# A change to a kernel

A Trainium2 kernel in raw Bass. Each change is traced through the code before it is run; then its result is given, and at the end why.

## The inputs

From the reference program:

~~~python
D_MODEL = 1024
BATCH = 1
SEQ = 1024
DEPTH = 2
N_A = DEPTH // 2
N_B = DEPTH - N_A
N_HEADS = 16
HEAD_DIM = D_MODEL // N_HEADS
CONV_WIDTH = 3
D_FF = ((8 * D_MODEL // 3 + 255) // 256) * 256
DILATED_GROUPS = ((128, 1), (512, 4), (2048, 16))
BLOCK = 128
EPS = 1e-6
kernel_name = "yoco_shortconv_dilated_alibi_trunk"
_drawn_inputs = setup_inputs
def setup_inputs(seed: int = 0) -> dict:
    key = jax.random.key(seed)
    ks = jax.random.split(key, 12)
    f32 = jnp.float32
    nrm = lambda k, shape, fan_in: jax.random.normal(k, shape, f32) * (fan_in ** -0.5)
    return {
        "x": jax.random.normal(ks[0], (BATCH, SEQ, D_MODEL), f32),
        "norm_g": 1.0 + 0.05 * jax.random.normal(ks[1], (DEPTH, 4, D_MODEL), f32),
        "conv_in_w": nrm(ks[2], (N_A, D_MODEL, 3 * D_MODEL), D_MODEL),
        "conv_w": nrm(ks[3], (N_A, CONV_WIDTH, D_MODEL), CONV_WIDTH),
        "conv_out_w": nrm(ks[4], (N_A, D_MODEL, D_MODEL), D_MODEL),
        "kv_norm_g": 1.0 + 0.05 * jax.random.normal(ks[5], (D_MODEL,), f32),
        "kv_w": nrm(ks[6], (D_MODEL, 2 * D_MODEL), D_MODEL),
        "q_w": nrm(ks[7], (N_B, D_MODEL, D_MODEL), D_MODEL),
        "o_w": nrm(ks[8], (N_B, D_MODEL, D_MODEL), D_MODEL),
        "ffn_in_w": nrm(ks[9], (DEPTH, D_MODEL, 2 * D_FF), D_MODEL),
        "ffn_out_w": nrm(ks[10], (DEPTH, D_FF, D_MODEL), D_FF),
    }
def setup_inputs(seed=0):
    import zlib
    import numpy as np
    out = dict(_drawn_inputs(seed))
    spreads = {}
    factors = {}
    for name, (base, spread) in spreads.items():
        noise = np.random.default_rng([zlib.crc32(name.encode()), seed]).standard_normal(out[name].shape)
        drawn = base * np.exp(spread * noise) if base else spread * noise
        out[name] = __import__('jax').numpy.asarray(drawn.astype(out[name].dtype))
    for name, factor in factors.items():
        out[name] = (out[name] * factor).astype(out[name].dtype)
    return out
~~~

## The kernel

This version passes the check below. Parts that the changes do not touch are left out, as marked.

~~~python
from contextlib import ExitStack
import numpy as np
import concourse.bass as bass
from concourse import mybir
F32 = mybir.dt.float32
F32R = mybir.dt.float32r
BF16 = mybir.dt.bfloat16
F16 = mybir.dt.float16
I32 = mybir.dt.int32
ALU = mybir.AluOpType
ACT = mybir.ActivationFunctionType
P = 128
HALF = 512
# ... lines 14 to 45 left out
        self.at = {pm: q for q, pm in enumerate(rounds)}
        self.last = {p: max(q for q, pm in enumerate(rounds) if pm[0] == p) for p in range(7)}
# ... lines 48 to 92 left out
        self.sem = sem
# ... lines 94 to 98 left out
    def at(self, phase, count):
        return self.sem, count + self.start[phase]
def trunk(nc, x, norm_g, conv_in_w, conv_w, conv_out_w, kv_norm_g, kv_w, q_w, o_w,
          ffn_in_w, ffn_out_w, out):
    _, SEQ, D = x.shape
# ... lines 104 to 107 left out
    HT = TT // 2
    HD = 64
    PAIRS = D // P
    STEPS = 2 * TT
    CHUNK = KT * P
    LEADS = 2 * 3 + HT
# ... lines 114 to 123 left out
    with ExitStack() as ctx:
        sem = lambda name: ctx.enter_context(nc.semaphore(name))
        keep = lambda name, shape, dt=F32: ctx.enter_context(nc.sbuf_tensor(name, [P, *shape], dt))
        ident = keep("ident", [P])
# ... lines 128 to 139 left out
        rden = keep("rden", [2])
# ... lines 141 to 144 left out
        def at(kb, name, shape, dt=F32):
            return nc.alloc_sbuf_tensor_at(name, [P, *shape], dt, offset=base + int(kb * KB))
# ... lines 147 to 150 left out
        x_lo = at(80, "x_lo", [KT, SEQ], F32R)
        y_hi = at(0, "y_hi", [KT, SEQ], F32R)
        y_lo_end = at(32, "y_lo_end", [KT // 2, SEQ], F32R)
# ... lines 154 to 165 left out
        y_lo_start = at(152, "y_lo_start", [KT // 2, SEQ], F32R)
# ... lines 167 to 179 left out
        u = at(204, "u", [SEQ + 2])
# ... lines 181 to 185 left out
        hid = at(204, "hid", [2, SEQ])
        hid_mix = [at(212 + 2 * i, f"hid_mix{i}", [HALF]) for i in range(2)]
        g_post = at(216, "g_post", [D])
        att = {"pt": at(8, "pt", [2, 2, SEQ], F32R),
               "v_split": [at((40, 168)[i], f"v_split{i}", [TT, 2, P], F32R) for i in range(2)],
               "k_stack": at(24, "k_stack", [2, 2, SEQ], F32R),
               "k_parts": at(152, "k_parts", [2, SEQ], F32R),
# ... lines 193 to 200 stand in the diff
        def w_split(n):
            if n < chunk0["attn"]:
# ... lines 203 to 219 left out
        psum = ctx.enter_context(nc.psum_tensor("banks", [P, 8, HALF], F32))
        bank = lambda b: psum[:, b, :]
        two_banks = lambda b: psum[:, b:b + 2, :].rearrange("p a c -> p (a c)")
# ... lines 223 to 234 left out
        spilled, stored = sem("spilled"), sem("stored")
        k_stacked = [sem(f"k_stacked{e}") for e in range(2)]
        q_stacked = [sem(f"q_stacked{e}") for e in range(2)]
        def signal(name, **per_phase):
            return Signal(sem(name), per_phase)
# ... lines 240 to 254 left out
        lead_turned = signal("lead_turned", attn=LEADS)
        v_turned = signal("v_turned", attn=2 * PAIRS)
# ... lines 257 to 263 stand in the diff
        mix_scaled = signal("mix_scaled", **with_left)
        down_hi = signal("down_hi", **of_down(2 * QN))
# ... lines 266 to 279 left out
        tc_hi_done = signal("tc_hi_done", norm1=3 * HT, norm3=3 * HT)
        lead_hi = signal("lead_hi", attn=LEADS)
        k_hi_done = signal("k_hi_done", attn=2 * PAIRS)
        q_hi_done = signal("q_hi_done", attn=2 * PAIRS)
        v_done = signal("v_done", attn=2 * PAIRS)
# ... lines 285 to 291 stand in the diff
        mix_first = signal("mix_first", conv_out=TT, oproj=TT)
        mix_done = signal("mix_done", conv_out=TT, oproj=TT, down0=TT, down1=TT)
# ... lines 294 to 323 left out
        lead_lo = signal("lead_lo", attn=LEADS)
        k_lo_done = signal("k_lo_done", attn=2 * PAIRS)
        q_lo_done = signal("q_lo_done", attn=2 * PAIRS)
# ... lines 327 to 335 stand in the diff
        c12_sum = signal("c12_sum", **of_down(HT))
        left_gained = signal("left_gained", **of_down(HT))
# ... lines 338 to 372 left out
        def place(s, last=False):
            if last and s >= 0:
                return 0, s // HT % 2, s % HT + HT * (s // TT)
            return s // STEPS, s % STEPS // TT, s % TT
        def apart(s, last):
# ... lines 378 to 419 left out
        def tile_finished(eng, ph, p, i):
            if i < HT - 1:
                eng.wait_ge(*down_tile.at(ph, (HT - 1) * plan.ends.index(p) + i + 1))
            else:
                eng.wait_ge(*down_done.at(ph, plan.last[p] + 1))
# ... lines 425 to 453 left out
        SCORE, PROB, OUT, TURN, PROJ = 0, 2, 4, 5, 6
# ... lines 455 to 465 left out
        def _(sp):
# ... lines 467 to 609 left out
            def stack_keys(r, e):
                moving, fixed = r
                sp.wait_ge(*k_lo_done.at("attn", moving * 2 + (2 * fixed + 2)))
# ... lines 613 to 617 left out
                for b in range(2):
                    sp.dma_start(att["k_stack"][b * HD:(b + 1) * HD, e].bitcast(F32),
                                 att["k_parts"][e * HD:(e + 1) * HD].bitcast(F32)).then_inc(k_stacked[e], 16)
            def stack_queries(r, h):
                moving, fixed = r
                cols = slice(h * HALF, (h + 1) * HALF)
                for e in range(2):
                    if e == 0:
                        sp.wait_ge(*q_lo_done.at("attn", moving * 2 + (2 * fixed + h + 1)))
# ... lines 627 to 636 left out
            def stack_first():
                for e in range(2):
                    sp.wait_ge(*k_lo_done.at("attn", 2))
                    for b in range(2):
                        sp.dma_start(att["k_stack"][b * HD:(b + 1) * HD, e].bitcast(F32),
                                     att["k_parts"][e * HD:(e + 1) * HD].bitcast(F32)).then_inc(k_stacked[e], 16)
                load_projection(5, 0)
                for h in range(2):
                    sp.wait_ge(*q_lo_done.at("attn", h + 1))
                    for e in range(2):
                        for b in range(2):
                            sp.dma_start(att["q_stack"][b * HD:(b + 1) * HD, e,
                                                        h * HALF:(h + 1) * HALF].bitcast(F32),
                                         att["q_parts"][e * HD:(e + 1) * HD, b].bitcast(F32)) \
# ... lines 651 to 678 left out
                sp.dma_start(out[0, t * P:(t + 1) * P, :], resid[:, t, :]).then_inc(stored, 16)
            sp.wait_ge(stored, 16 * TT)
# ... lines 681 to 687 stand in the diff
                passes = [(w, a, k) for w, a in ((0, x_hi), (0, x_lo), (1, x_hi))
                          for k in range(KT)]
                for i, (w, a, k) in enumerate(passes):
                    mm = pe.matmul(bank(out_bank), w_of[:, w, k * P:(k + 1) * P],
                                   a[:, k, h * HALF:(h + 1) * HALF],
                                   start=(i == 0), stop=(i == len(passes) - 1))
                    if i == len(passes) - 1:
                        mm.then_inc((chunk_done if h else half_done).sem, 1)
# ... lines 696 to 721 left out
            def turn_tile(ph, t, src):
# ... lines 723 to 726 left out
                for k in range(KT):
                    mm = pe.transpose(psum[:, b + k // 4, (k % 4) * P:(k % 4 + 1) * P],
                                      src[:, k, :], ident[:])
                mm.then_inc(xt_turned.sem, 1)
# ... lines 731 to 748 left out
            def turn_output(t):
                if t == HT:
                    pe.wait_ge(*o_done.at("attn", STEPS * (PAIRS - 1) + STEPS - HT + 1))
                    pe.wait_ge(*mix_first.at("oproj", HT - 1 + 1))
                else:
                    pe.wait_ge(*o_done.at("attn", STEPS * PAIRS))
# ... lines 755 to 757 left out
                for k in range(KT):
                    mm = pe.transpose(psum[:, b + k // 4, (k % 4) * P:(k % 4 + 1) * P],
                                      by_tile(resid[:, t, :])[:, k, :], ident[:])
                mm.then_inc(xt_turned.sem, 1)
            def turn_lead(j):
                t0, q, many = lead(j)
                if many == 1:
                    pe.wait_ge(*o_done.at("attn", STEPS * (PAIRS - 1) + HT + t0 + 1))
                pe.wait_ge(*lead_lo.at("attn", j))
                for t in range(many):
                    for k in range(2):
                        mm = pe.transpose(lead_banks(j)[:, t, k, :],
                                          by_tile(resid[:, t0 + t, :])[:, 2 * q + k, :], ident[:])
                mm.then_inc(lead_turned.sem, 1)
            token_rows = {"conv_out": (lambda k: y_hi[:, k], y_lo_rows),
                          "oproj": (lambda k: x_hi[:, k], lambda k: x_lo[:, k])}
            def tile_chunk(ph, norm_ph, c, t):
                half, q = c % KT // HT, c % HT
                last = q == HT - 1
# ... lines 777 to 784 left out
                elif q == 0 and ph == "oproj" and half:
                    pe.wait_ge(*(max_done if t < 2 else pl_done).at("attn", STEPS * PAIRS))
                elif ph == "oproj" and not half and t < HT:
                    pe.wait_ge(*lead_lo.at("attn", 7 + t if last else 3 * (t // 2) + q + 1))
                    if q == 0 and t < 2:
                        pe.wait_ge(*q_lo_done.at("attn", 2 * PAIRS - 1 + t))
# ... lines 791 to 794 left out
                for i, (a, w, k) in enumerate(passes):
                    mm = pe.matmul(bank(token_bank(ph, half, t)), a(2 * q + k)[:, t * P:(t + 1) * P],
# ... lines 797 to 799 left out
                if t % HT == HT - 1:
                    mm.then_inc(chunk_done.sem, 1)
                elif last:
                    mm.then_inc(tok_done.sem, 1)
# ... lines 804 to 839 left out
            def up_product(ph, norm_ph, n, p):
# ... lines 841 to 858 left out
                for i, (a, b, q) in enumerate(passes):
                    mm = pe.matmul(bank(b_out), up_split[:, p, a, q * P:(q + 1) * P],
                                   block(RIGHT_OF[p], b)[:, q, :],
                                   start=(i == 0), stop=(i == len(passes) - 1))
                mm.then_inc(up_done.sem, 1)
# ... lines 864 to 869 left out
            def down_layer(ph, norm_ph, turning):
                up = ph.replace("down", "up")
                NP = plan.pairs
# ... lines 873 to 889 left out
                def tile_product(q, i):
                    p, m = plan.product(q)
                    b_out = down_bank(p in (M5, M4, M7, M2), i)
                    first, last = (m == NP - 1, m == 0) if p == M6 else (m == 0, m == NP - 1)
# ... lines 894 to 897 left out
                    for j, (a, b) in enumerate(passes):
                        mm = pe.matmul(bank(b_out), side[:, a, 0, i * P:(i + 1) * P], side[:, b, 1, :],
                                       start=(p in (M3, M5, M1, M2) and first and j == 0),
                                       stop=(last and j == len(passes) - 1), skip_group_check=True)
                    if i == HT - 1 and q < QN - 2:
                        mm.then_inc(down_done.sem, 1)
                    elif i == HT - 1 and q == QN - 1:
                        mm.then_inc(down_done.sem, 2)
                    elif i < HT - 1 and last:
                        mm.then_inc(down_tile.sem, 1)
# ... lines 908 to 920 left out
            def project(r, i):
# ... lines 922 to 925 left out
                if i == 0:
# ... lines 927 to 929 left out
                    if pos == 0:
                        pe.wait_ge(*q_lo_done.at("attn", done - 1))
                    elif pos == 1:
                        pe.wait_ge(*q_lo_done.at("attn", done))
                    elif pos in (2, 4):
                        pe.wait_ge(*k_lo_done.at("attn", done + pos // 2))
                    else:
                        pe.wait_ge(*vv_lo.at("attn", done + pos // 2))
                n, k = i // KT, i % KT
                w, a = ((0, x_hi), (0, x_lo), (1, x_hi))[n]
                mm = pe.matmul(bank(PROJ + pos % 2), w_split(chunk0["attn"] + c)[:, w, k * P:(k + 1) * P],
                               a[:, k, h * HALF:(h + 1) * HALF],
                               start=(i == 0), stop=(i == PER_HALF - 1))
                if i == PER_HALF - 1:
                    mm.then_inc((chunk_done if h else half_done).sem, 1)
            def turn_values(r, h, b=PROJ + 1):
                moving, fixed = r
                before = moving * 2 + (2 * fixed + h)
                pe.wait_ge(*v_done.at("attn", before + 1))
                pe.wait_ge(*vv_lo.at("attn", before))
                for j in range(4):
                    mm = pe.transpose(psum[:, b, j * P:(j + 1) * P],
                                      att["v_t"][:, j * P:(j + 1) * P], ident[:])
                mm.then_inc(v_turned.sem, 1)
            def attend(a, s0, s1, filled, last=False):
                moving, fixed = a
                steps = moving * STEPS + fixed * STEPS
                def scores(s):
                    over, e, i = place(s, last)
                    pair = fixed + over
                    n_keys = (i + 1) * P
                    pe.wait_ge(*max_done.at("attn", steps + s - apart(s, last)))
                    if i % 4 == 0:
                        halves = moving * 2 + (2 * pair + 1 + i // 4)
                        pe.wait_ge(q_stacked[e], halves * 32)
                    if i == 0:
                        pe.wait_ge(k_stacked[e], moving * 32 + (pair + 1) * 32)
                    b = SCORE + apart(s, last)
                    for lo in range(0, n_keys, HALF):
                        hi = min(lo + HALF, n_keys)
                        for n in range(2):
                            mm = pe.matmul(psum[:, b + lo // HALF, 0:hi - lo],
                                           att["q_stack"][:, e, i * P:(i + 1) * P],
                                           att["k_stack"][:, e, n, lo:hi],
                                           start=(n == 0), stop=(n == 1))
                    mm.then_inc(s_done.sem, 1)
                def turn_probs(s):
                    _, _, i = place(s, last)
                    pe.wait_ge(*exp_done.at("attn", steps + (s + 1)))
                    b = PROB
                    pe.wait_ge(*pl_done.at("attn", steps + s))
                    if last and s == TT:
                        pe.wait_ge(*lead_lo.at("attn", 6))
                    for j in range(i + 1):
                        mm = pe.transpose(psum[:, b + j // 4, (j % 4) * P:(j % 4 + 1) * P],
                                          att["scores"][:, s % 2, j * P:(j + 1) * P], ident[:])
                    mm.then_inc(p_turned.sem, 1)
                def outputs(s):
                    over, e, i = place(s, last)
# ... lines 989 to 1007 stand in the diff
                        tile_chunk("oproj", "norm3", c, t)
# ... lines 1009 to 1015 stand in the diff
                        turn_probs(s)
                        if s < LEADS:
# ... lines 1018 to 1029 stand in the diff
                    turn_output(HT + 1)
                    return
                for s in range(s0, s1):
# ... lines 1033 to 1035 left out
                    def fill(r0, r1):
                        for i in range(first + r0 * RUN, first + r1 * RUN):
                            project(nxt, i)
# ... lines 1039 to 1046 stand in the diff
                    fill(min(third, runs), min(2 * third, runs))
                    if s in TURNED_AT:
                        turn_values(nxt, TURNED_AT[s])
                    fill(min(2 * third, runs), runs)
            def project_first(pos, i):
                part, h = OPENING[pos]
                if i == 0:
                    if h == 0:
                        pe.wait_ge(*lo_ready.at("attn", part + 1))
                    if pos == 2:
                        pe.wait_ge(*xl_ready.at("norm2", TT))
                        pe.wait_ge(*k_lo_done.at("attn", 1))
                    elif pos == 3:
                        pe.wait_ge(*v_done.at("attn", 1))
                    elif pos == 4:
                        pe.wait_ge(*k_lo_done.at("attn", 2))
                    elif pos == 5:
                        pe.wait_ge(*q_lo_done.at("attn", 1))
                n, k = i // KT, i % KT
                w, a = ((0, x_hi), (0, x_lo), (1, x_hi))[n]
                mm = pe.matmul(bank(PROJ + pos % 2),
# ... lines 1068 to 1070 left out
                if i == PER_HALF - 1:
                    mm.then_inc((chunk_done if h else half_done).sem, 1)
            pe.wait_ge(*xl_ready.at("norm2", TT // 2))
            for i in range(6 * PER_HALF):
                if i in TURNS:
                    turn("norm2", TURNS[i])
                if i in (3 * PER_HALF + KT, 5 * PER_HALF + KT):
                    turn_values((0, 0), i // PER_HALF // 2 - 1, TURN)
# ... lines 1079 to 1081 left out
            for n in range(2):
                mm = pe.matmul(psum[:, SCORE, 0:P], att["q_stack"][:, 0, 0:P],
                               att["k_stack"][:, 0, n, 0:P], start=(n == 0), stop=(n == 1))
            mm.then_inc(s_done.sem, 1)
            attend((0, 0), 0, 2, STEPS)
            pe.wait_ge(*vv_lo.at("attn", 2))
# ... lines 1088 to 1094 left out
            down_layer("down1", "norm4", False)
        @program.scalar
        def _(act):
# ... lines 1098 to 1104 stand in the diff
                    return
                s = n % RAW_RING
                if chunk0["attn"] <= n < chunk0["oproj"] + 2:
                    act.wait_ge(w_scaled.sem, moving + (n - chunk0["attn"] + 1
                                                        + w_scaled.start["attn"]))
# ... lines 1110 to 1120 left out
                elif n == chunk0["oproj"] + KT - 1:
                    act.wait_ge(*pv_done.at("attn", STEPS * PAIRS))
# ... lines 1123 to 1126 left out
                act.copy(w_split(n)[:, 0, :], raw(n)).then_inc(hi_ready.sem, 1)
# ... lines 1128 to 1132 left out
            def high_part(ph, t):
                act.wait_ge(*xt_turned.at(ph, t + 1))
                act.copy(tile_of(x_hi, t), by_tile(two_banks(turn_bank(ph, t)))) \
                    .then_inc(xh_ready.sem, 1)
            def lead_high(j):
                act.wait_ge(*lead_turned.at("attn", j + 1))
                act.copy(lead_rows(x_hi, j), lead_banks(j)).then_inc(lead_hi.sem, 1)
            def output_high(t):
                act.wait_ge(*xt_turned.at("oturn", t - HT + 1))
                act.copy(tile_of(x_hi, t), by_tile(two_banks(turn_bank("oturn", t)))) \
# ... lines 1143 to 1149 left out
            def t3_high(ph, t):
                act.wait_ge(*t3_done.at(ph, t + 1))
                act.copy(in_block(T3_X, 0, t), in_rows(t3, t)).then_inc(t3_hi_done.sem, 1)
            def xr_high(ph, t):
                act.wait_ge(*xt_turned.at(ph, t + 1))
                act.copy(in_rows(xr, t), half_bank(turn_bank(ph, t))).then_inc(xr_done.sem, 1)
            def b22_high(ph, t):
                act.wait_ge(*xt_turned.at(ph, t + 1))
                act.copy(in_block(B22_X, 0, t), half_bank(turn_bank(ph, t) + 1)).then_inc(xh_ready.sem, 1)
# ... lines 1159 to 1163 left out
            def sums_high(ph, t, i):
# ... lines 1165 to 1167 left out
                act.copy(in_block(m, 0, t), src).then_inc(tc_hi_done.sem, 1)
# ... lines 1169 to 1174 left out
            def up_high(ph, k):
# ... lines 1176 to 1191 left out
                act.copy(up_split[:, p, 0, :], src).then_inc(up_hi.sem, 1)
# ... lines 1193 to 1320 left out
            def up_layer(ph, norm_ph, down):
# ... lines 1322 to 1324 left out
                for k in range(PRODUCTS * FT):
# ... lines 1326 to 1330 left out
                    if p == 1:
                        act.wait_ge(*up_done.at(ph, k + 1))
                        act.wait_ge(*hid1_done.at(ph, n))
                        act.copy(first_up[:], bank(up_bank(k))).then_inc(s1_done.sem, 1)
# ... lines 1335 to 1342 left out
            def down_layer(ph, norm_ph):
                pre = norm_ph == "norm2"
                def take_m3(i):
                    tile_finished(act, ph, M3, i)
                    act.copy(acc_half(HT + i, 1), bank(down_bank(False, i))).then_inc(m3_taken.sem, 1)
# ... lines 1348 to 1351 left out
                def take_m1(i):
# ... lines 1353 to 1355 left out
                    act.copy(acc_half(i, 0), bank(down_bank(False, i))).then_inc(m1_taken.sem, 1)
# ... lines 1357 to 1410 left out
            act.dma_start(x_spill.rearrange("t p d -> p t d"), resid[:]).then_inc(spilled, 16)
            def project(r, pos, order=ORDER):
# ... lines 1413 to 1418 left out
                if part == 0:
# ... lines 1420 to 1422 left out
                    act.copy(att["k_parts"][:, 0, cols], bank(b)) \
                        .then_inc(k_hi_done.sem, 1)
                elif part == 1:
                    act.wait_ge(*v_turned.at("attn", moving * 2 + (2 * fixed + h)))
                    act.copy(att["v_t"][:], bank(b)).then_inc(v_done.sem, 1)
                else:
# ... lines 1429 to 1431 left out
                    act.activation(att["q_parts"][:, 0], bank(b), ACT.Copy,
                                   scale=-float(HD) ** -0.5).then_inc(q_hi_done.sem, 1)
            def values_high(r, h, b=PROJ + 1):
                moving, fixed = r
                act.wait_ge(*v_turned.at("attn", moving * 2 + (2 * fixed + h + 1)))
                act.copy(att["v_split"][fixed % 2][:, 4 * h:4 * h + 4, :, 0:HD],
                         bank(b).rearrange("p (j e d) -> p j e d", e=2, d=HD)) \
                    .then_inc(vv_hi.sem, 1)
            def attend(a, s0, s1, filled, last=False):
                moving, fixed = a
                steps = moving * STEPS + fixed * STEPS
                chunk = lambda pair, c: prepare(chunk0["attn"] + 3 * (pair + 1) + 2 + c,
                                                moving if isinstance(moving, int) else moving * 3)
                def probs_high(s):
                    n = (place(s, last)[2] + 1) * P
                    act.wait_ge(*p_turned.at("attn", steps + (s + 1)))
# ... lines 1448 to 1470 stand in the diff
                        if s + 1 < STEPS:
                            exponentials(steps, s + 1, last)
                        if s == HT + 1:
                            act.dma_start(g_post[:, HALF:], row(norm_g[1, 1, HALF:])).then_inc(post_in, 16)
                        if LEADS - HT <= s < LEADS:
                            x_again(s - (LEADS - HT))
                        if s in TILE_TAKEN_AT:
                            if s == TT - 1:
                                for e in range(2):
                                    act.wait_ge(q_stacked[e], 64 * PAIRS)
# ... lines 1481 to 1489 stand in the diff
                    for t in range(HT, TT):
                        output_high(t)
                        x_again(t)
                    return
                for s in range(s0, s1):
# ... lines 1495 to 1505 stand in the diff
                    if s in TAKEN_AT:
                        project((moving, fixed + 1), TAKEN_AT.index(s))
            def exponentials(steps, s, last=False):
                n = (place(s, last)[2] + 1) * P
                act.wait_ge(*max_done.at("attn", steps + (s + 1)))
                act.wait_ge(*rden_done.at("attn", steps + (s - 1)))
                act.activation(att["scores"][:, s % 2, 0:n], att["scores"][:, s % 2, 0:n],
                               ACT.Exp, bias=neg_max[:, s % 2:s % 2 + 1], scale=-1.0,
                               accum_out=den[:, s % 2:s % 2 + 1]).then_inc(exp_done.sem, 1)
# ... lines 1515 to 1520 left out
            values_high((0, 0), 0, TURN)
            project((0, 0), 3, OPENING)
            project((0, 0), 4, OPENING)
            prepare(chunk0["attn"] + 4)
# ... lines 1525 to 1532 stand in the diff
            attend((0, PAIRS - 2), 2, STEPS, STEPS)
            attend((0, PAIRS - 1), 0, STEPS, 0, True)
# ... lines 1535 to 1538 left out
        def _(dve):
            grant(dve, lo_ready, u_done, tap_done, ymul_done, yl_done, mix_first, mix_done, x_new_right,
                  up_lo, u2_done, u3_done, c22_done, c21_done, c12_done, c11_done,
# ... lines 1542 to 1549 stand in the diff
                    return
                dve.wait_ge(hi_ready.sem, moving + (n + 1 + CREDIT))
                dve.tensor_tensor(w_split(n)[:, 1, :], raw(n), f32(w_split(n)[:, 0, :]), ALU.subtract) \
# ... lines 1553 to 1562 left out
            def lead_low(j):
                dve.wait_ge(*lead_hi.at("attn", j + 1))
                dve.tensor_tensor(lead_rows(x_lo, j), lead_banks(j), f32(lead_rows(x_hi, j)),
                                  ALU.subtract).then_inc(lead_lo.sem, 1)
# ... lines 1567 to 1617 left out
            def right_added(ph, t):
# ... lines 1619 to 1621 left out
                dve.scalar_tensor_tensor(out=x_tile, in0=right(mixed(ph, t)),
                                         scalar=rstd1[:, t:t + 1], in1=x_tile,
                                         op0=ALU.mult, op1=ALU.add).then_inc(x_new_right.sem, 1)
            def whole_added(ph, t):
# ... lines 1626 to 1631 left out
                dve.scalar_tensor_tensor(out=by_tile(resid[:, t, :]), in0=mixed(ph, t),
                                         scalar=rstd1[:, t:t + 1], in1=by_tile(resid[:, t, :]),
                                         op0=ALU.mult, op1=ALU.add).then_inc(x_new_right.sem, 1)
# ... lines 1635 to 1966 left out
            dist, neg_log, bias = att["dist"][:], att["neg_log"][:], att["bias"][:]
# ... lines 1968 to 2001 left out
            def project(r, pos, order=ORDER):
# ... lines 2003 to 2007 left out
                if part == 0:
                    dve.wait_ge(*k_hi_done.at("attn", count))
                    dve.tensor_tensor(att["k_parts"][:, 1, cols], bank(b),
                                      f32(att["k_parts"][:, 0, cols]), ALU.subtract) \
                       .then_inc(k_lo_done.sem, 1)
                elif part == 2:
                    dve.wait_ge(*q_hi_done.at("attn", count))
                    dve.scalar_tensor_tensor(out=att["q_parts"][:, 1], in0=bank(b),
# ... lines 2016 to 2018 left out
                       .then_inc(q_lo_done.sem, 1)
            def values_low(r, h, b=PROJ + 1):
                moving, fixed = r
                dve.wait_ge(*vv_hi.at("attn", moving * 2 + (2 * fixed + h + 1)))
                v = att["v_split"][fixed % 2][:, 4 * h:4 * h + 4]
                dve.tensor_tensor(v[:, :, :, HD:P],
                                  bank(b).rearrange("p (j e d) -> p j e d", e=2, d=HD),
                                  f32(v[:, :, :, 0:HD]), ALU.subtract).then_inc(vv_lo.sem, 1)
            def head_bias(moving, fixed, e, part):
                cols = slice((1 - part) * HALF, (2 - part) * HALF)
                dve.wait_ge(*slope_ready.at("attn", moving + (fixed + 1)))
                dve.scalar_tensor_tensor(out=bias[:, cols], in0=dist[:, cols], scalar=slope[:, e:e + 1],
                                         in1=neg_log[:, cols], op0=ALU.mult, op1=ALU.add) \
# ... lines 2032 to 2036 left out
            def last_bias(e, part, count):
                cols = slice((1 - part) * HALF, (2 - part) * HALF)
                dve.scalar_tensor_tensor(out=bias[:, cols], in0=dist[:, cols], scalar=slope[:, e:e + 1],
                                         in1=neg_log[:, cols], op0=ALU.mult, op1=ALU.add) \
                   .then_inc(bias_ready.sem, 1)
                dve.wait_ge(*bias_ready.at("attn", 4 * PAIRS - 2 + count))
            def negated_scores(steps, s, last=False):
                n = (place(s, last)[2] + 1) * P
                dve.wait_ge(*s_done.at("attn", steps + (s + 1)))
                dve.wait_ge(*p_turned.at("attn", steps + (s - 1)))
                dve.sem_inc(held, 1)
                dve.tensor_tensor_reduce(
                    out=att["scores"][:, s % 2, 0:n], in0=psum_row(SCORE + apart(s, last), n),
                    in1=att["bias"][:, SEQ - n:SEQ], scale=1.0, scalar=3e38,
                    op0=ALU.add, op1=ALU.min,
                    accum_out=neg_max[:, s % 2:s % 2 + 1]).then_inc(max_done.sem, 1)
            def attend(a, s0, s1, filled, last=False):
                moving, fixed = a
                steps = moving * STEPS + fixed * STEPS
                chunk = lambda pair, c: prepare(chunk0["attn"] + 3 * (pair + 1) + 2 + c,
                                                moving if isinstance(moving, int) else moving * 3)
                def probs_low(s):
                    n = (place(s, last)[2] + 1) * P
                    dve.wait_ge(*ph_done.at("attn", steps + (s + 1)))
                    dve.tensor_tensor(att["pt"][:, s % 2, 1, 0:n],
                                      psum_row(PROB, n),
                                      f32(att["pt"][:, s % 2, 0, 0:n]), ALU.subtract) \
                       .then_inc(pl_done.sem, 1)
                def invert(s):
                    dve.wait_ge(*exp_done.at("attn", steps + (s + 1)))
# ... lines 2067 to 2083 stand in the diff
                    project((0, fixed), 5)
                    biases = 0
                    for s in range(STEPS):
                        if s + 1 in (HT, TT, TT + HT):
                            dve.wait_ge(*max_done.at("attn", steps + (s + 1)))
                            for part in range(1 if s + 1 == HT else 2):
                                biases += 1
# ... lines 2091 to 2111 stand in the diff
                        output_low(t)
                    return
                for s in range(s0, s1):
# ... lines 2115 to 2117 left out
                    other_head = s + 1 in (TT, STEPS)
                    if other_head:
                        dve.wait_ge(*max_done.at("attn", steps + (s + 1)))
# ... lines 2121 to 2130 stand in the diff
                    if s < filled and s % STEPS in CHUNK_AT:
                        chunk(fixed + s // STEPS, CHUNK_AT[s % STEPS])
                    if s in TAKEN_AT:
# ... lines 2134 to 2142 left out
            values_low((0, 0), 0, TURN)
# ... lines 2144 to 2148 left out
            values_low((0, 0), 1, TURN)
# ... lines 2150 to 2164 left out
        def _(pool):
# ... lines 2166 to 2177 left out
            def inverse_root(sums, means, out_, t, before, mean_sig, rstd_sig, ph):
                pool.wait_ge(*before.at(ph, t + 1))
                pool.tensor_scalar(means[:, t:t + 1], sums[:, t:t + 1], 1.0 / D, EPS,
                                   ALU.mult, ALU.add).then_inc(mean_sig.sem, 1)
# ... lines 2182 to 2186 left out
            def first_mean(ph, t):
                pool.wait_ge(*sq0_done.at(ph, t + 1))
                pool.tensor_scalar(mean0[:, t:t + 1], square0[:, t:t + 1], 1.0 / D, EPS,
                                   ALU.mult, ALU.add).then_inc(mean0_done.sem, 1)
# ... lines 2191 to 2193 left out
            def first_root(ph, t):
                pool.wait_ge(*sq1_done.at(ph, t + 1))
                pool.wait_ge(*mean0_done.at(AFTER[ph], t + 1))
                pool.tensor_scalar(mean1[:, t:t + 1], square1[:, t:t + 1], 1.0 / D,
                                   mean0[:, t:t + 1], ALU.mult, ALU.add).then_inc(mean1_done.sem, 1)
# ... lines 2199 to 2243 left out
            def left_added(ph, t):
                pool.wait_ge(*mix_scaled.at(ph, t + 1))
                x_tile = left(by_tile(resid[:, t, :]))
                pool.tensor_tensor(x_tile, x_tile, left(mixed(ph, t)), ALU.add).then_inc(x_new.sem, 1)
            def sums_low(ph, t, i):
                m, src = ((T1_X, in_rows(xr, t)), (T2_X, in_rows(t3, t)), (T4_X, t4_tile[:]))[i]
                pool.wait_ge(*tc_hi_done.at(ph, 3 * (t - HT) + i + 1))
                pool.tensor_tensor(in_block(m, 1, t), src, in_block(m, 0, t).bitcast(F32),
                                   ALU.subtract).then_inc(tc_lo_done.sem, 1)
            def down_layer(ph, norm_ph):
# ... lines 2254 to 2259 left out
                def gain_left(i):
                    t = HT + i
                    pool.wait_ge(*sq0_done.at(ph, i + 1))
                    pool.tensor_scalar(mean0[:, t:t + 1], square0[:, t:t + 1], 1.0 / D, EPS,
                                       ALU.mult, ALU.add).then_inc(mean0_done.sem, 1)
                    pool.tensor_tensor(acc_half(t, 0), acc_half(t, 0), g_post[:, 0:HALF], ALU.mult) \
                        .then_inc(left_gained.sem, 1)
                def whole_root(i):
# ... lines 2268 to 2270 left out
                    pool.tensor_scalar(mean1[:, t:t + 1], square1[:, t:t + 1], 1.0 / D,
                                       mean0[:, t:t + 1], ALU.mult, ALU.add).then_inc(mean1_done.sem, 1)
# ... lines 2273 to 2376 left out
~~~

## The check

Each version is built for the chip and then run in the instruction-level simulator with its race detector on. The run must end, and the outputs must be finite and agree with the reference within bounds. A version can fail by a data race, a semaphore race, a deadlock, NaN or inf, wrong values, a read of memory that it has not written, or a refusal by the build. The simulator fills memory that was never written with NaN and refuses most reads of bytes that still belong to an earlier tile.

## Change 1, to the kernel above

~~~diff
--- before.py
+++ after.py
@@ -193,8 +193,7 @@
                "q_stack": at(144, "q_stack", [2, SEQ], F32R),
                "q_parts": at(192, "q_parts", [2, HALF], F32R), "scores": at(196, "scores", [2, SEQ]),
                "neg_log": at(204, "neg_log", [SEQ]), "bias": at(208, "bias", [SEQ]),
-               "dist": at(212, "dist", [SEQ], F16), "v_t": at(214, "v_t", [HALF]),
-               "o_second": at(216, "o_second", [P]), "o_sum": at(216.5, "o_sum", [P])}
+               "dist": at(212, "dist", [SEQ], F16), "v_t": at(214, "v_t", [HALF])}
         dist_i = at(8, "dist_i", [SEQ], I32)
         def raw(n):
             return (raw_first if n < chunk0["attn"] else raw_second)[:, n % RAW_RING, :]
@@ -257,7 +256,6 @@
         s_done = signal("s_done", attn=STEPS * PAIRS)
         p_turned = signal("p_turned", attn=STEPS * PAIRS)
         pv_done = signal("pv_done", attn=STEPS * PAIRS)
-        o_turned = signal("o_turned", attn=STEPS * PAIRS)
         hi_ready = signal("hi_ready", **chunks)
         c_done = signal("c_done", conv_in=2 * KT)
         yh_done = signal("yh_done", conv_in=2 * KT)
@@ -285,7 +283,6 @@
         vv_hi = signal("vv_hi", attn=2 * PAIRS)
         exp_done = signal("exp_done", attn=STEPS * PAIRS)
         ph_done = signal("ph_done", attn=STEPS * PAIRS)
-        second_done = signal("second_done", attn=STEPS * PAIRS)
         o_scaled = signal("o_scaled", attn=STEPS * PAIRS)
         lo_ready = signal("lo_ready", **chunks)
         u_done = signal("u_done", conv_in=2 * KT)
@@ -327,9 +324,8 @@
         vv_lo = signal("vv_lo", attn=2 * PAIRS)
         max_done = signal("max_done", attn=STEPS * PAIRS)
         pl_done = signal("pl_done", attn=STEPS * PAIRS)
-        sum_done = signal("sum_done", attn=STEPS * PAIRS)
+        o_done = signal("o_done", attn=STEPS * PAIRS)
         rden_done = signal("rden_done", attn=STEPS * PAIRS)
-        o_done = signal("o_done", attn=STEPS * PAIRS)
         setup_step = signal("setup_step", norm0=3)
         gain_step = signal("gain_step", norm2=4)
         dist_ready = signal("dist_ready", attn=1)
@@ -681,7 +677,7 @@
         @program.tensor
         def _(pe):
             grant(pe, lead_turned, half_done, chunk_done, tok_done, down_done, down_tile, up_done, xt_turned, v_turned, s_done, p_turned,
-                  pv_done, o_turned)
+                  pv_done)
             def weights(n, ph, moving=0):
                 pe.wait_ge(*lo_ready.at(ph, moving + n))
             def half_product(w_of, out_bank, h, hook=None):
@@ -989,19 +985,13 @@
                     pair = fixed + over
                     pe.wait_ge(*pl_done.at("attn", steps + (s + 1)))
                     pe.wait_ge(*vv_lo.at("attn", moving * 2 + (2 * pair + 1 + i // 4)))
-                    pe.wait_ge(*sum_done.at("attn", steps + s))
+                    pe.wait_ge(*o_done.at("attn", steps + s))
                     for j in range(i + 1):
-                        mm = pe.matmul(psum[:, OUT, 0:2 * P].rearrange("p (n q) -> p n q", n=2),
-                                       att["v_split"][pair % 2][:, j, e, :],
-                                       att["pt"][:, s % 2, :, j * P:(j + 1) * P],
-                                       start=(j == 0), stop=(j == i))
+                        for n in range(2):
+                            mm = pe.matmul(psum[:, OUT, 0:P], att["pt"][:, s % 2, n, j * P:(j + 1) * P],
+                                           att["v_split"][pair % 2][:, j, e, :],
+                                           start=(j == 0 and n == 0), stop=(j == i and n == 1))
                     mm.then_inc(pv_done.sem, 1)
-                def turn_part(s):
-                    pe.wait_ge(*sum_done.at("attn", steps + (s + 1)))
-                    pe.wait_ge(*o_done.at("attn", steps + s))
-                    if last and s + 1 in range(LEADS - HT, LEADS):
-                        pe.wait_ge(*lead_lo.at("attn", s + 2))
-                    pe.transpose(psum[:, TURN, 0:P], att["o_sum"][:], ident[:]).then_inc(o_turned.sem, 1)
                 if last:
                     def unit(c, t):
                         weights(c + 1, "oproj")
@@ -1009,7 +999,6 @@
                     for s in range(STEPS):
                         if s + 1 < STEPS:
                             scores(s + 1)
-                        turn_part(s - 2)
                         if s in UNITS_WITHIN:
                             unit(*UNITS_WITHIN[s])
                         outputs(s - 1)
@@ -1018,12 +1007,10 @@
                             turn_lead(s)
                         if 1 <= s <= len(UNITS):
                             unit(*UNITS[s - 1])
-                    turn_part(STEPS - 2)
                     unit(HT, 2)
                     outputs(STEPS - 1)
                     unit(HT, 3)
                     unit(HT + 1, 1)
-                    turn_part(STEPS - 1)
                     turn_output(HT)
                     unit(HT + 1, 2)
                     unit(HT + 1, 3)
@@ -1039,8 +1026,6 @@
                     third = (runs + 2) // 3
                     fill(0, min(third, runs))
                     scores(s + 1)
-                    if s >= 2:
-                        turn_part(s - 2)
                     turn_probs(s)
                     if s >= 1:
                         outputs(s - 1)
@@ -1098,7 +1083,7 @@
             grant(act, hi_ready, c_done, yh_done, sq0_done, mix_scaled, sq1_done, sq2_done, xh_ready,
                   up_hi, s1_done, silu1_done, silu2_done, down_hi, m3_taken, m5_taken, m1_taken,
                   xn_first, xr_done, t3_hi_done,
-                  tc_hi_done, lead_hi, k_hi_done, q_hi_done, v_done, vv_hi, exp_done, ph_done, second_done,
+                  tc_hi_done, lead_hi, k_hi_done, q_hi_done, v_done, vv_hi, exp_done, ph_done,
                   o_scaled)
             def prepare(n, moving=0):
                 if n >= CHUNKS:
@@ -1448,23 +1433,18 @@
                     act.wait_ge(*pv_done.at("attn", steps + (s - 1)))
                     act.copy(att["pt"][:, s % 2, 0, 0:n], psum_row(PROB, n)) \
                         .then_inc(ph_done.sem, 1)
-                def second_part(s):
+                def scaled(s):
                     act.wait_ge(*pv_done.at("attn", steps + (s + 1)))
-                    act.wait_ge(*sum_done.at("attn", steps + s))
-                    act.copy(att["o_second"][:], psum[:, OUT, P:2 * P]).then_inc(second_done.sem, 1)
-                def divide(s):
-                    act.wait_ge(*o_turned.at("attn", steps + (s + 1)))
                     act.wait_ge(*rden_done.at("attn", steps + (s + 1)))
                     over, e, i = place(s, last)
                     pair = fixed + over
                     act.activation(resid[:, i, bass.ds(moving * P + (pair * P + e * HD), HD)],
-                                   psum[:, TURN, HD:P], ACT.Copy, scale=rden[:, s % 2:s % 2 + 1]) \
+                                   psum[:, OUT, HD:P], ACT.Copy, scale=rden[:, s % 2:s % 2 + 1]) \
                         .then_inc(o_scaled.sem, 1)
                 if last:
                     project((0, fixed), 5)
                     for s in range(STEPS):
-                        divide(s - 2)
-                        second_part(s - 1)
+                        scaled(s - 1)
                         probs_high(s)
                         if s < LEADS:
                             lead_high(s)
@@ -1481,9 +1461,7 @@
                             first_square("oproj", TILE_TAKEN_AT[s])
                         if s in LAST_CHUNK_AT:
                             prepare(chunk0["oproj"] + LAST_CHUNK_AT[s])
-                    divide(STEPS - 2)
-                    second_part(STEPS - 1)
-                    divide(STEPS - 1)
+                    scaled(STEPS - 1)
                     prepare(chunk0["oproj"] + KT - 1)
                     act.dma_start(g_post[:, 0:HALF], row(norm_g[1, 1, 0:HALF])).then_inc(post_in, 16)
                     act.dma_start(g_pre[:], row(norm_g[1, 2])).then_inc(pre_in, 16)
@@ -1495,11 +1473,9 @@
                     nxt = (moving, fixed + 1 + s // STEPS)
                     if s in SPLIT_AT:
                         values_high(nxt, SPLIT_AT[s])
-                    if s >= 2:
-                        divide(s - 2)
                     probs_high(s)
                     if s >= 1:
-                        second_part(s - 1)
+                        scaled(s - 1)
                     exponentials(steps, s + 1)
                     if s < filled and s % STEPS in CHUNK_AT:
                         chunk(fixed + s // STEPS, CHUNK_AT[s % STEPS])
@@ -1525,8 +1501,8 @@
             values_high((0, 0), 1, TURN)
             project((0, 0), 5, OPENING)
             exponentials(0, 0)
+            act.wait_ge(spilled, 16)
             attend((0, 0), 0, 2, STEPS)
-            act.wait_ge(spilled, 16)
             with act.Fori(0, PAIRS // 2 - 1) as g:
                 for pp in range(2):
                     attend((g * 2, pp), 2, STEPS + 2, STEPS + 2)
@@ -1542,8 +1518,8 @@
                   v_sum_done, hid1_done, hid2_done, mix_made,
                   down_lo, dve_sum, m4_added, c11_sum, c21_sum, c22_part, c22_sum, t3_done, t3_lo_done, tc_done, xn_ready,
                   xl_ready, table_step, bias_ready, slope_ready,
-                  lead_lo, k_lo_done, q_lo_done, vv_lo, max_done, pl_done, sum_done,
-                  rden_done, o_done)
+                  lead_lo, k_lo_done, q_lo_done, vv_lo, max_done, pl_done, o_done,
+                  rden_done)
             f32 = lambda a: a.bitcast(F32)
             def prepare(n, moving=0):
                 if n >= CHUNKS:
@@ -2067,17 +2043,12 @@
                     dve.wait_ge(*o_done.at("attn", steps + (s - 1)))
                     dve.reciprocal(rden[:, s % 2:s % 2 + 1], den[:, s % 2:s % 2 + 1]) \
                        .then_inc(rden_done.sem, 1)
-                def sum_parts(s):
-                    dve.wait_ge(*second_done.at("attn", steps + (s + 1)))
-                    dve.wait_ge(*o_turned.at("attn", steps + s))
-                    dve.tensor_tensor(att["o_sum"][:], psum[:, OUT, 0:P], att["o_second"][:],
-                                      ALU.add).then_inc(sum_done.sem, 1)
                 def halves_added(s):
                     dve.wait_ge(*o_scaled.at("attn", steps + (s + 1)))
                     over, e, i = place(s, last)
                     pair = fixed + over
                     o_tile = resid[:, i, bass.ds(moving * P + (pair * P + e * HD), HD)]
-                    dve.scalar_tensor_tensor(out=o_tile, in0=psum[:, TURN, 0:HD],
+                    dve.scalar_tensor_tensor(out=o_tile, in0=psum[:, OUT, 0:HD],
                                              scalar=rden[:, s % 2:s % 2 + 1], in1=o_tile,
                                              op0=ALU.mult, op1=ALU.add).then_inc(o_done.sem, 1)
                 if last:
@@ -2091,21 +2062,18 @@
                                 last_bias(place(s + 1, last)[1], part, biases)
                         if s + 1 < STEPS:
                             negated_scores(steps, s + 1, last)
-                        halves_added(s - 2)
                         if s - 1 in LAST_CHUNK_AT:
                             prepare(chunk0["oproj"] + LAST_CHUNK_AT[s - 1])
                         if s - 1 in TILE_TAKEN_AT:
                             if s == TT:
                                 dve.wait_ge(post_in, 16 * 3)
                             take_output("oproj", 0, TILE_TAKEN_AT[s - 1])
-                        sum_parts(s - 1)
+                        halves_added(s - 1)
                         probs_low(s)
                         if s < LEADS:
                             lead_low(s)
                         invert(s)
-                    halves_added(STEPS - 2)
                     prepare(chunk0["oproj"] + HT + 2)
-                    sum_parts(STEPS - 1)
                     halves_added(STEPS - 1)
                     prepare(chunk0["oproj"] + KT - 1)
                     for t in range(HT, TT):
@@ -2121,10 +2089,8 @@
                         head_bias(moving, fixed + (s + 1) // STEPS, (s + 1) // TT % 2, 0)
                     negated_scores(steps, s + 1)
                     probs_low(s)
-                    if s >= 2:
-                        halves_added(s - 2)
                     if s >= 1:
-                        sum_parts(s - 1)
+                        halves_added(s - 1)
                     invert(s)
                     if other_head:
                         head_bias(moving, fixed + (s + 1) // STEPS, (s + 1) // TT % 2, 1)
~~~

### Trace

1. Hunks in order.
   - `att`: drops `o_second` (216 KB) and `o_sum` (216.5 KB).
   - Signals: `o_turned`, `second_done` and `sum_done` go. `o_done` moves up one line.
   - Tensor grant: loses `o_turned`.
   - `outputs`: waits on `o_done`. It now makes `pt` stationary and `v_split` moving, into `psum[:, OUT, 0:P]`. `turn_part` is deleted along with its four call sites.
   - Scalar: `second_part` and `divide` merge into `scaled`, which reads `psum[:, OUT, HD:P]` and runs at s-1.
   - `act.wait_ge(spilled, 16)` moves ahead of the first `attend`.
   - Vector: grant edited. `sum_parts` is deleted. `halves_added` reads `psum[:, OUT, 0:HD]` and runs at s-1.

2. Arithmetic of the new product. Does the transposed form give the same numbers? Matmul is `lhsT.T @ rhs`. `pt[:, s%2, n, j*P:(j+1)*P]` is [128 keys, 128 queries], and `v_split[..][:, j, e, :]` is [128 keys, 128], with columns 0:64 high and 64:128 low (`values_high` writes `0:HD`, `values_low` writes `HD:P`). The output is [128 queries, 128]: columns 0:64 hold P·v_hi and 64:128 hold P·v_lo. Summing n=0 and n=1 in PSUM replaces the old ADD of columns 0:P and P:2P. The old transpose put queries on partitions; the new form has them there already. `scaled` takes 64:128 times `rden`, and `halves_added` adds 0:64 times `rden`. The values are the same up to fp32 summation order.

3. Accumulation flags and legality. At i=0 there are two matmuls: start at (j=0,n=0), stop at (j=0,n=1). At i=7 there are 16, with start once and stop at (7,1). One group is open in bank 4, so the first matmul's clearing of has_written over the bank, as the Trainium skill's PSUM page describes, harms no other group. The operands are F32R on 128 partitions, and the output is 128 fp32 = 512 bytes of one bank. The ScalarE input is one PSUM operand. `halves_added` has one PSUM tensor input plus resid in SBUF, so the limit of one PSUM tensor input is kept.

4. Bank 4 hazards. Can PE write OUT while ACT or DVE still reads it? `outputs(s)` waits `o_done` at steps+s, so every halves_added through s-1 is complete. `halves_added(s-1)` waits `o_scaled` at steps+s, so ACT's read of the same step precedes it. `scaled` waits `pv_done`. The chain is PE, ACT, DVE, PE with no two overlapping. A single o_done wait covers both readers.

5. Deadlock in the general loop, at trip s=5. PE: scores(6), turn_probs(5), outputs(4). ACT: probs_high(5), scaled(4), exponentials(6). DVE: negated_scores(6), probs_low(5), halves_added(4), invert(5).
   - outputs(4) needs pl_done 5 (probs_low(4)) and o_done 4 (halves_added(3)), both from DVE's trip 4.
   - scaled(4) needs pv_done 5 and rden_done 5, the latter from invert(4) in trip 4.
   - halves_added(4) needs o_scaled 5, which sits after probs_high(5); that needs p_turned 6, and turn_probs(5) needs exp_done 6 from ACT's trip 4.
   - exponentials(6) needs max_done 7, which DVE issues first in trip 5.

   No cycle appears.

6. Coverage of steps. First attend: s=0 does none, s=1 does step 0. The hardware loop's s=2..17 does 1..16, where 16 is step 0 of the next pair. Pair 6 runs s=2..15 and does 1..14. The last attend at s=0 does -1: `place(-1, True)` gives over -1, e=1, i=7, which is step 15 of pair 6. After the loop, `STEPS - 1` is done. All three engines are called with s-1, so each step occurs once.

7. `rden` slots. Does invert(s) overwrite a value still needed? Slot s%2 was last read by scaled(s-2) and halves_added(s-2); invert waits o_done steps+s-1, which includes step s-2. At DVE trip s, halves_added(s-1) has already been issued, so the wait can be met. `den` is still protected by exponentials' wait on `rden_done`. Closed.

8. First write of resid. Formerly divide began at s=2, after the spill wait. Now scaled(0) runs at s=1 of the first attend and writes resid while `x_spill` may be reading it. The moved `act.wait_ge(spilled, 16)` stands before that attend on the same engine, and ACT issued the DMA earlier. DVE's later add is ordered through `o_scaled`. The move closes this.

9. Waits lost with `turn_part`. It carried `sum_done`, `o_done` at steps+s and, in the last pair, `lead_lo`.
   - turn_lead for j<6 has no o_done wait for tiles of pairs 0..5. At last s=0, outputs(-1) now waits o_done 112-1=111 before turn_lead(0), above the 96 needed.
   - turn_lead(6) waits o_done 112+4+0+1=117, step 4, which DVE produces at its trip 5, a trip earlier than before.
   - The `lead_lo` wait for leads 6..9 protected bank TURN against the next turn_part. `turn_part` no longer writes TURN, and successive leads wait `lead_lo` at j.

10. The last attend's order. PE at s: scores(s+1), unit, outputs(s-1), turn_probs(s), lead. ACT: scaled(s-1), probs_high(s), lead_high(s). DVE: negated_scores, take_output, halves_added(s-1), probs_low(s), lead_low(s), invert(s). scaled(s-1) newly needs rden_done from invert(s-1) at DVE's trip s-1; that trip needs only ACT's trip s-1 work. probs_high no longer precedes a divide of s-2. No circle.

11. The tail. turn_output(HT) used to follow turn_part(15). Does its bank pair still conflict with OUT? It waits o_done 125 (step 12 of pair 7) and mix_first HT. The line setting b is left out. The old code still had ACT and DVE reads of TURN pending there, so on the printed waits the pair is not 4-5; the mix_first wait suits the token banks. HT+1 onwards waits `o_done` at 128, all of OUT. Resid tile 4 is finished at step 12, so the read is covered.

12. Freed memory and names. `g_post` at 216 overlaid `o_second`; the ACT DMA into its low half still comes after scaled(15). Printed uses of the removed names are all deleted. The left-out lines are unchanged and cannot be checked for them.

13. Weighing. Riskiest new access: ACT's write of resid at step 0, one trip earlier, closed by the moved spill wait. Next is single-bank reuse of OUT, closed by the `o_done` wait in `outputs`. No fault has been found; the forecast is that the version passes, with the remaining doubt in the unseen bank assignments.

Verdict before the run: it passes the check (chance of passing: 85 in 100).

### Result

The version passed the check. It also gave the right result on a Trainium2 chip.

## Why change 1 passed

A near version failed with a data race:

~~~text
RaceCondition: Single-core race (core 0)
WRITE(resid_65) without proper synchronization with prior op READ(resid_65) that updates spilled to 16, but this WRITE only waited on spilled >= 0. The prior op is SDMA packets on HWDGE queue of Activation (qActDynamicHW) engines 0,1,2,3,4,5,6,7,8,9,10,11,12,13,14,15 (#3 on engine 0).
Prior Instruction I-13718 : ACT DMACopy out=[dt.float32@x_spill_set:[[1024, 128], [131072, 8], [1, 1024]]] in=[dt.float32@resid_65_set:[[8192, 128], [1024, 8], [1, 1024]]] queue=qActDynamicHW mode=Copy oob_is_err=True cce_op=AluOpType.bypass single_packet=False ant_dge_precooked=True  update:S[spilled]+=16
[cut]
~~~

From that version to this one:

~~~diff
--- before.py
+++ after.py
@@ -1502,6 +1502,6 @@
             project((0, 0), 5, OPENING)
             exponentials(0, 0)
+            act.wait_ge(spilled, 16)
             attend((0, 0), 0, 2, STEPS)
-            act.wait_ge(spilled, 16)
             with act.Fori(0, PAIRS // 2 - 1) as g:
                 for pp in range(2):
~~~

The risky place is the first attention output. In the old kernel `divide(s - 2)` was guarded by `if s >= 2`, so `attend((0, 0), 0, 2, STEPS)` wrote nothing into `resid`, and a wait on `spilled` after that call was early enough. The new `scaled(s - 1)` is guarded by `if s >= 1`, so step 0 is scaled inside that call, at s=1, into `resid[:, 0, ...]`. The DMA `act.dma_start(x_spill..., resid[:])` may still be reading those bytes.

The line that keeps it right is `act.wait_ge(spilled, 16)`, now ahead of the call. The near version differs only in having it after the call, and its message reports a `WRITE(resid_65)` that "only waited on spilled >= 0" against that DMA's read. The writer's id is cut; likely it is `scaled(0)`. That ACT issued the DMA itself orders nothing. The rule is in the message and in the Trainium skill's DMA page: only the full increment of 16 means the transfer has landed. `halves_added(0)` follows through `o_scaled`.

The merged bank is also covered: `outputs(s)` waits `o_done` at steps+s, `halves_added` waits `o_scaled`, and `scaled` waits `pv_done`, so PE, ACT and DVE take turns on OUT. The chip run also gave the right result.

The trace in hindsight. The forecast was right. Step 8 decided it: it found the write moved from s=2 to s=1 and the moved wait that covers it, and the near version's race confirms both.

Step 10 has two false statements. "probs_high no longer precedes a divide of s-2": in the old code `divide(s - 2)` came before `probs_high(s)`, in both loops. "that trip needs only ACT's trip s-1 work": `negated_scores` also waits `s_done` and `p_turned`, which PE raises. Neither changes the conclusion.

Step 9 (the 96, and t0=0 for lead 6) rested on the left-out `lead`. Step 11 inferred the bank pair from the old code because the line setting b is left out. The pass settles both doubts for these runs.

To carry over. When a change drops a pipeline stage so that a buffer's first write comes a trip earlier, find the DMA that may still be reading that buffer and check that the wait for its full increment stands before the new first write, even when the same engine issued the DMA.
